# A change to a kernel

A Trainium2 kernel in raw Bass. Each change is traced through the code before it is run; then its result is given, and at the end why.

## The inputs

From the reference program:

~~~python
D_MODEL = 1024
BATCH = 1
SEQ = 512
DEPTH = 1
CONV_CH = D_MODEL
CONV_WIDTH = 31
N_HEADS = 16
HEAD_DIM = 64
ATTN_DIM = N_HEADS * HEAD_DIM
DILATION_GROUPS = ((128, 1), (512, 4), (2048, 16))
ATTN_BLOCK = 128
D_FF = 2816
FFN_CONV_WIDTH = 3
EPS = 1e-6
SPLITS = (2 * CONV_CH, 2 * CONV_CH + ATTN_DIM, 2 * CONV_CH + 2 * ATTN_DIM, 2 * CONV_CH + 3 * ATTN_DIM)
IN_COLS = 2 * CONV_CH + 3 * ATTN_DIM + 2 * D_MODEL
DEPTH_2 = 2
CHUNK = 64
Q_BLOCK = 128
N_MIXERS = 3
HEAD_DIM_2 = D_MODEL // N_HEADS
INNER = N_HEADS * HEAD_DIM_2
IDX_HEADS = 8
IDX_DIM = 64
TOPK_MAX = 256
DIFF_HEADS = N_HEADS // 2
DIFF_DIM = HEAD_DIM_2
ROPE_THETA = 10000.0
LN_EPS = 1e-5
RMS_EPS = 1e-5
ALPHA = (2.0 * DEPTH_2) ** 0.25
BETA = (8.0 * DEPTH_2) ** -0.25
A_IN = 4 * INNER + IDX_HEADS * IDX_DIM + IDX_HEADS + IDX_DIM
B_IN = 4 * INNER
C_IN = 4 * INNER
_drawn_inputs = setup_inputs
def setup_inputs(seed=0):
    out = dict(first_inputs(seed))
    for name, value in second_inputs(seed + 1).items():
        if name != "x":
            out[name + "_2"] = value
    return out
def setup_inputs(seed=0):
    import zlib
    import numpy as np
    out = dict(_drawn_inputs(seed))
    spreads = {}
    factors = {'gate_b': 8.0, 'conv_b': 3.847, 'q_norm_g': 3.914, 'k_norm_g': 3.407, 'ffn_conv_b': 3.867}
    for name, (base, spread) in spreads.items():
        noise = np.random.default_rng([zlib.crc32(name.encode()), seed]).standard_normal(out[name].shape)
        drawn = base * np.exp(spread * noise) if base else spread * noise
        out[name] = __import__('jax').numpy.asarray(drawn.astype(out[name].dtype))
    for name, factor in factors.items():
        out[name] = (out[name] * factor).astype(out[name].dtype)
    return out
~~~

## The kernel

This version passes the check below. Parts that the changes do not touch are left out, as marked.

~~~python
from contextlib import ExitStack
import math
import numpy as np
import concourse.bass as bass
from concourse import mybir
ALU = mybir.AluOpType
ACT = mybir.ActivationFunctionType
F32 = mybir.dt.float32
F32R = mybir.dt.float32r
I32 = mybir.dt.int32
P = 128
S = 512
D = 1024
KT = D // P
NT = S // P
HEADS = 16
PAIRS = HEADS // 2
# ... lines 18 to 22 left out
IDX_HEADS = 8
K_TOP = min(256, S // 4)
ALPHA = (2.0 * 2) ** 0.25
BIG = 1e30
# ... lines 27 to 32 left out
for _n, _w in (("norm1_g", KT), ("gate_b", 2 * KT), ("conv_w", KT * TAPS), ("conv_b", KT), ("conv_norm_g", KT),
               ("q_norm_g", 1), ("k_norm_g", 1), ("norm2_g", KT), ("ffn_w0", 2 * FT), ("ffn_w1", 2 * FT),
               ("ffn_w2", 2 * FT), ("ffn_b", 2 * FT), ("ln_g0", KT), ("ln_g1", KT), ("ln_b0", KT), ("ln_b1", KT),
               ("half", 2), ("one", 1)):
    VEC[_n] = (_at, _w)
# ... lines 38 to 65 stand in the diff
        ahead = 1 if n + 1 < len(GROUPS) else 0
        first = a + (1 if n else 0)
        for i in range(first, b + ahead):
            order += [("val", i), ("upgate", i)]
        order += [("down", n, c) for c in range(KT)]
    return order
def chunk_plan():
    plan = []
# ... lines 74 to 92 stand in the diff
def chunk_width(key):
    if key[0] == "down":
# ... lines 95 to 100 left out
class Engine:
# ... lines 102 to 107 left out
    def wait(self, tokens):
        for sem, value, at in tokens:
            self.time = max(self.time, at)
            if self.reached.get(sem.name, 0) < value:
                self.reached[sem.name] = value
                self.queue.append(lambda e, s=sem, v=value: e.wait_ge(s, v))
    def run(self, fn, after=(), cost=0.1):
# ... lines 115 to 117 left out
        self.queue.append(lambda e: fn(e).then_inc(self.sem, 1))
        return (self.sem, self.count, self.time + LAG)
    def silent(self, fn, after=(), cost=0.0):
# ... lines 121 to 133 left out
        self.pending = False
    def release(self, tokens):
        self.free = tokens
        self.pending = False
class Block:
    def __init__(self, nc, ctx, io):
# ... lines 140 to 144 left out
        def at(name, kib, shape, dt=F32):
            return nc.alloc_sbuf_tensor_at(name, [P] + shape, dt, offset=base + int(kib * K))
# ... lines 147 to 152 left out
        self.r0v = at("r0v", 76, [PAIRS, NT, P])
        self.r1 = at("r1", 92, [KT, S])
        self.r1v = at("r1v", 92, [PAIRS, NT, P])
        self.gates = at("gates", 108, [2 * KT, S])
# ... lines 157 to 160 left out
        self.qi_both = [[at(f"qi_both{c}{a}", 108 + 4 * c + 2 * a, [S], F32R) for a in range(2)] for c in range(4)]
        self.ki_both = at("ki_both", 124, [S], F32R)
# ... lines 163 to 168 stand in the diff
        self.a_lo = at("a_lo", 156, [KT, S], F32R)
        self.q_both = [[at(f"q_both{s}{a}", 140 + 8 * s + 2 * a, [S], F32R) for a in range(2)] for s in range(2)]
# ... lines 171 to 179 left out
        self.raw = [at(f"raw{s}", 180 + 2 * s, [S]) for s in range(2)]
# ... lines 181 to 184 left out
        self.half = [at(f"half{s}", 184 + 2 * s, [S]) for s in range(2)]
        self.cos = at("cos", 184, [S])
        self.sin = at("sin", 186, [S])
        self.alibi = [at(f"alibi{s}", 188 + 2 * s, [S]) for s in range(2)]
        self.stick = at("stick", 188, [1280])
        self.select = at("select", 188, [1280])
# ... lines 191 to 194 left out
        self.full = at("full", 199, [P], F32R)
        self.small = at("small", 199.5, [384])
# ... lines 197 to 202 stand in the diff
        self.sbank = psum[3:5]
        self.tbank = psum[5:7]
# ... lines 205 to 215 left out
        self.plan = chunk_plan()
# ... lines 217 to 222 left out
        self.n_filled = 0
# ... lines 224 to 227 left out
        self.beside = None
    def load(self, slot, out, in_, after=()):
# ... lines 230 to 236 left out
    def mm(self, out, lhsT, rhs, start, stop, after=(), signal=False, resumed=False):
        def fn(e):
            return e.matmul(out, lhsT, rhs, start=start, stop=stop, skip_group_check=resumed)
        cost = max(out.shape[-1], P) / 2400 * (1 if lhsT.dtype == F32R else 4)
        return self.pe.run(fn, after, cost) if signal else self.pe.silent(fn, after, cost)
    def turn(self, out, in_, ident, after=(), signal=False):
# ... lines 243 to 245 left out
    def a_op(self, out, in_, func, after=(), **kw):
        return self.act.run(lambda e: e.activation(out, in_, func, **kw), after, 0.07 + size(out) * 0.00086 + 0.09 * len(kw))
    def v_copy(self, out, in_, after=()):
        return self.dve.run(lambda e: e.tensor_copy(out, in_), after, 0.07 + size(out) * 0.0008)
    def v_tt(self, out, a, b, op, after=()):
# ... lines 251 to 256 left out
    def v_stt(self, out, a, s, b, op0, op1, after=()):
        return self.dve.run(lambda e: e.scalar_tensor_tensor(out, a, s, b, op0, op1), after, 0.07 + size(out) * 0.00115)
    def v_fill(self, out, value, after=()):
        return self.dve.run(lambda e: e.memset(out, value), after, 0.07 + size(out) * 0.0006)
    def p_tt(self, out, a, b, op, after=()):
        return self.pool.run(lambda e: e.tensor_tensor(out, a, b, op), after, 0.06 + size(out) * 0.00225)
    def p_ts(self, out, a, s1, s2, op0, op1, after=()):
        return self.pool.run(lambda e: e.tensor_scalar(out, a, s1, s2, op0, op1), after, 0.06 + size(out) * 0.0012)
    def tt(self, out, a, b, op, after=()):
        ready = through(after)
# ... lines 267 to 290 left out
        b.pending = True
        return b
    def acquire(self, b):
        self.need(lambda: not b.pending)
        self.pe.wait(b.free)
    def start(self, steps, time=None):
        self.resume(self.pe.time if time is None else time, steps)
    def resume(self, time, steps):
        self.now = time
        wait = next(steps, None)
        if wait is not None:
# ... lines 302 to 304 left out
    def pop(self):
        first = min(self.due, key=lambda d: d[0:2])
        self.due.remove(first)
        assert first[0] < self.pe.time + 200
        self.resume(first[0], first[2])
    def pace(self):
        while self.due and min(d[0] for d in self.due) <= self.pe.time:
            self.pop()
# ... lines 313 to 315 left out
    def got(self, table, key):
        self.need(lambda: key in table)
        return table[key]
    def know(self, table, key):
        while key not in table:
            yield 0.3
        return table[key]
# ... lines 323 to 325 left out
    def tick(self):
        self.pace()
        while self.beside is not None and self.dve.time < self.pe.time + 0.5:
            if self.aside() == "idle":
                break
    def aside(self):
        step = next(self.beside, "end")
        if step == "end":
            self.beside = None
        return step
    def drain_aside(self):
        while self.beside is not None:
            if self.aside() == "idle":
                self.pop()
    def streams(self):
# ... lines 341 to 354 left out
        after = [self.chunk_hi[c - 3], self.chunk_lo[c - 3]] if c >= 3 else []
# ... lines 356 to 367 left out
    def split(self, c, after):
        s = c % 3
        w = chunk_width(self.plan[c])
        raw, hi, lo = self.w_raw[c % 3][:, 0:w], self.w_hi[s][:, 0:w], self.w_lo[s][:, 0:w]
# ... lines 372 to 383 left out
        b.pending = True
# ... lines 385 to 391 left out
    def tiles(self, keys, hi, lo, ready, evict, n_k=KT):
        for key in keys:
            while key[0] in ("q", "k", "qa", "ka", "qb", "kb") and key[1] >= 2 and 2 * key[1] - 3 not in self.s_done:
                yield "idle"
            c = self.take(key)
            b = self.bank()
            b.open = True
            for k in range(n_k):
                last = k == n_k - 1
                tok = self.unit(c, b, k, hi, lo, ready, last)
                if last:
                    self.finish_tile(key, c, b, tok, evict)
                self.tick()
                yield
    def two_tiles(self, keys, hi, lo, ready, evict, n_k=KT, known=None):
        cs = [self.take(key) for key in keys]
        bs = []
        for key in keys:
            bs.append(self.bank())
            bs[-1].open = True
        for k in range(n_k):
            last = k == n_k - 1
            while known is not None and k not in known and self.in_heads:
                yield "idle"
            for key, c, b in zip(keys, cs, bs):
                tok = self.unit(c, b, k, hi, lo, ready, last)
                if last:
                    self.finish_tile(key, c, b, tok, evict)
                self.tick()
                yield
    def values(self, name, ready, v_all, out_ready, scale):
        banks = [self.psum[5], self.psum[6], self.psum[7], self.psum[2]]
        for half in range(2):
            for c4 in range(4):
                c = self.take((name, 4 * half + c4))
                wh, wl = self.w_hi[c % 3], self.w_lo[c % 3]
                for j in range(2):
                    k = 2 * c4 + j
                    cols = slice(j * S, (j + 1) * S)
                    last = k == KT - 1
                    for t in range(NT):
                        b = banks[t]
                        toks = slice(t * P, (t + 1) * P)
                        if k == 0:
                            self.acquire(b)
                            b.open = True
                        end = j == 1 and t == NT - 1
                        self.mm(b.ap[:, :], self.x_hi[:, k, toks], wh[:, cols], k == 0, False, ready(k) + [self.got(self.chunk_hi, c)])
                        self.mm(b.ap[:, :], self.x_lo[:, k, toks], wh[:, cols], False, False)
                        tok = self.mm(b.ap[:, :], self.x_hi[:, k, toks], wl[:, cols], False, last,
# ... lines 442 to 444 left out
                        if last:
                            b.open = False
                            self.pace()
                            out = v_all[:, 4 * half:4 * half + 4, t, :]
                            src = b.ap[:, :].rearrange("p (a d) -> p a d", a=4)
                            after = [tok] + out_ready()
                            if t % 2 and scale is None:
                                done = self.v_copy(out, src, after)
                            elif t % 2:
                                done = self.v_ts(out, src, scale[:, t:t + 1], None, ALU.mult, after=after)
                            elif scale is None:
                                done = self.a_op(out, src, ACT.Copy, after)
                            else:
                                done = self.a_op(out, src, ACT.Identity, after, scale=scale[:, t:t + 1])
                            b.release([done])
                            for p in range(4):
                                self.v_ready.setdefault(4 * half + p, []).append(done)
                        self.tick()
                        yield
    def column_sums(self, b, col, acc, start, last, after):
        for t in range(NT):
            tok = self.mm(b.ap[:, col + t:col + t + 1], acc[:, t * P:(t + 1) * P], self.ones, start and t == 0,
                          last and t == NT - 1, after if t == 0 else (), signal=last and t == NT - 1)
        return tok
    def rsqrt(self, m, y, t, ready):
        tok = self.v_ts(y.bitcast(I32), m.bitcast(I32), -0.5, MAGIC, ALU.mult, ALU.add, [ready])
        for _ in range(3):
            tok = self.v_tt(t, y, y, ALU.mult, [tok])
            tok = self.v_stt(t, t, -0.5, m, ALU.mult, ALU.mult, [tok])
            tok = self.v_stt(y, t, 1.5, y, ALU.add, ALU.mult, [tok])
        return tok
    def spread(self, b, y, after):
        for t in range(NT):
            tok = self.mm(b.ap[:, t * P:(t + 1) * P], y[:, t:t + 1].to_broadcast([P, P]), self.ident[:, :], t == 0,
# ... lines 479 to 483 left out
        tok = self.column_sums(b, 0, acc, True, True, ready)
        yield [tok]
        m, t = self.stat_m, self.stat_t
        tok = self.v_ts(m, b.ap[:, 0:NT], 1.0 / D, eps, ALU.mult, ALU.add, [tok])
        b.release([tok])
        tok = self.rsqrt(m, y, t, tok)
# ... lines 490 to 492 left out
    def parts(self, hi, lo, src, ready, after=(), scale=None):
        ready = list(ready) + list(after)
# ... lines 495 to 504 left out
    def stacked(self, tiles, src, ready, scale=1.0, low=None):
        ready = list(ready)
        yield ready
        own = [slice(0, 64), slice(64, 128)]
        his = [self.a_op(tiles[a][own[a], :], src[own[a], :], ACT.Copy, ready, scale=scale) for a in range(2)]
        toks = list(his)
        for a in range(2):
            yield [his[a]]
            hi = tiles[a][own[a], :]
            if low is not None:
                toks.append(self.load(f"both{a}", tiles[a][own[1 - a], :].bitcast(F32), hi.bitcast(F32), ready + [his[a]]))
            lo = tiles[a][own[1 - a], :] if low is None else low[own[a], :]
            toks.append(self.v_stt(lo, src[own[a], :], scale, hi.bitcast(F32), ALU.mult, ALU.subtract, ready + [his[a]]))
        return toks
    def stacked_pair(self, p, j, src, ready, scale=1.0):
        s = p % 2
        ready = list(ready) + (yield from self.slot_free(p))
        if j == 0:
            return (yield from self.stacked(self.q_both[s], src, ready, scale))
        return (yield from self.stacked(self.k_both[s], src, ready, scale, self.k_lo[s]))
# ... lines 525 to 551 left out
    def load_x(self, j, after=()):
        return self.load(f"x{j}", self.r1[:, 2 * j:2 * j + 2, :], self.io["x"][:, 2 * j:2 * j + 2, :], after)
    def first_norm(self):
# ... lines 555 to 566 left out
        tok = self.vec_in
        sums = {}
# ... lines 569 to 606 left out
    def hl(self, k):
        return self.x_lo[:, k, :]
    def pad(self, c):
# ... lines 610 to 629 left out
    def conv(self):
# ... lines 631 to 633 left out
        for c in range(KT):
# ... lines 635 to 651 left out
            done = self.v_tt(even, even, odd[:, :], ALU.add, last)
# ... lines 653 to 666 left out
        self.pad_free[c] = [done, self.conv_sq]
    def pad_known(self, c):
        while c not in self.pad_free:
            if c not in self.conv_done:
                self.aside()
            yield 0.6
        return self.pad_free[c]
# ... lines 674 to 679 left out
        after = [tok] + (yield from self.know(self.wide_ready, "h"))
# ... lines 681 to 688 left out
    def qk_evict(self, key, b, tok):
# ... lines 690 to 725 left out
        toks = {}
        for j in range(2):
            yield [wide_y[j]]
            b = yield from self.bank_soon()
            for t in range(NT):
                cols = slice(t * P, (t + 1) * P)
                tok = self.mm(b.ap[:, cols], self.tmp[j][:, cols], self.ident[:, :], t == 0, t == NT - 1, [wide_y[j]],
                              signal=t == NT - 1)
# ... lines 734 to 737 left out
        self.qk_ready[p] = toks[0] + toks[1]
# ... lines 739 to 744 left out
        toks[j] = yield from self.stacked_pair(p, j, r, [t])
    def slot_free(self, p):
        return (yield from self.know(self.s_done, 2 * p - 3)) if p >= 2 else []
    OFF = (0, 128, 384, 768)
    KOFF = (0, 512, 1024, 896)
    def score_tile(self, h, i, b, off, start, signal):
# ... lines 751 to 753 left out
        rows = slice(i * P, (i + 1) * P)
# ... lines 755 to 757 left out
    def soft_min(self, h, i, b, off, tok):
# ... lines 759 to 761 left out
        bias, ready = self.bias(h, i)
        src = b.ap[:, off:off + n]
# ... lines 764 to 772 left out
    def scores_a(self, h):
        b0, b1 = self.sbank
        self.pe.wait(self.got(self.qk_ready, h // 2))
# ... lines 776 to 793 left out
    def scores_b(self, h):
        b0 = self.sbank[0]
# ... lines 796 to 802 left out
        def steps():
# ... lines 804 to 812 left out
            for i in (0, 3, 1, 2):
                pr = self.prob[s][:, self.OFF[i]:self.OFF[i] + P * (i + 1)]
                ready[i] = self.p_ts(pr, pr, self.row_inv[s][:, i:i + 1], 0.0, ALU.mult, ALU.add, [inv, self.exps[h][i]])
            self.p_ready[h] = ready
        self.start(steps())
    def turn_keys(self, h, j, b, off, signal):
        ready = self.got(self.p_ready, h)
        for i in range(j, NT):
            src = self.prob[h % 2][:, self.OFF[i] + j * P:self.OFF[i] + (j + 1) * P]
            n = off + (i - j) * P
            tok = self.turn(b.ap[:, n:n + P], src, self.ident[:, :], [ready[i]], signal=signal and i == NT - 1)
# ... lines 824 to 830 stand in the diff
        t2 = self.v_tt(lo, b.ap[:, 0:n], hi.bitcast(F32), ALU.subtract, after + [t])
        b.release([t2])
        for j in js:
            self.pt_ready[(h, j)] = [t, t2]
    def turns_a(self, h):
        b0, b1 = self.tbank
        self.acquire(b0)
        k0 = self.turn_keys(h, 0, b0, 0, True)
        b0.pending = True
        self.start(self.turn_parts(h, b0, 0, 512, k0, (0,)))
        self.acquire(b1)
        self.turn_keys(h, 1, b1, 0, False)
        k1 = self.turn_keys(h, 3, b1, 384, True)
        b1.pending = True
        self.start(self.turn_parts(h, b1, 512, 512, k1, (1, 3)))
    def turns_b(self, h):
        b0 = self.tbank[0]
        self.acquire(b0)
        k2 = self.turn_keys(h, 2, b0, 0, True)
        self.t_done[h] = [k2]
        b0.pending = True
        self.start(self.turn_parts(h, b0, 1024, 256, k2, (2,)))
    def split_v(self, p, v_all):
        after = (yield from self.know(self.v_ready, p)) + self.pv_done.get(2 * p - 1, [])
        yield after
        his, toks = [], []
# ... lines 857 to 861 left out
        for hi, lo, src, t in his:
# ... lines 863 to 865 left out
    def weigh(self, h, hi, lo, ready, b):
        p, a = h // 2, h % 2
        self.acquire(b)
        self.pe.wait(self.got(self.v_split, p))
        order = (0, 1, 3, 2)
# ... lines 871 to 877 left out
        self.pv_done[h] = [tok]
        b.pending = True
        def steps():
            own = slice(64 * a, 64 * a + 64)
            other = slice(64 - 64 * a, 128 - 64 * a)
            half = self.half_o[a]
# ... lines 884 to 891 left out
            self.o_ready.setdefault(p, []).append(t2)
# ... lines 893 to 895 left out
    def fill(self, n):
        for _ in range(n):
            if next(self.dense, "end") in ("end", "idle"):
                return False
            self.n_filled += 1
        return True
    def ripe(self, tokens, banks):
# ... lines 903 to 924 stand in the diff
            if ask is None:
                del waiting[n]
    def reset_heads(self):
        self.qk_ready, self.s_done, self.t_done, self.pv_done = {}, {}, {}, {}
# ... lines 929 to 936 stand in the diff
            if all((h, j) in self.pt_ready for j in range(NT)) and h // 2 in self.v_split:
                return [t for j in range(NT) for t in self.pt_ready[(h, j)]] + self.v_split[h // 2]
        def weighing():
            for h in range(HEADS):
                if h % 2 == 0:
                    self.start(self.split_v(h // 2, v_all))
                yield lambda: (list(self.p_ready[h].values()) if h in self.p_ready else None, [t0, t1])
                self.turns_a(h)
                yield lambda: ([], [t0])
                self.turns_b(h)
                yield lambda: (weights(h), [self.obank])
                self.weigh(h, self.pt_hi, self.pt_lo, lambda j: self.got(self.pt_ready, (h, j)), self.obank)
# ... lines 949 to 962 stand in the diff
            self.alibi_in[h] = self.load(f"alibi{s}", self.alibi[s][:, :], self.io["alibi"][h], self.bias_used.get(h - 2, []))
    def first_mixers(self):
        self.glu_done, self.pad_free, self.conv_done = {}, {}, {}
        self.gate_slot, self.gate_ready, self.n_gates = {}, {}, 0
        self.v_ready = {}
        self.reset_heads()
        self.alibi_in = {}
        self.half_o = self.half
# ... lines 971 to 974 left out
        def ready(k):
            return self.h_ready[k]
        self.beside = self.conv()
        glu = [(n, c) for c in range(KT) for n in ("aval", "agate")]
        for _ in self.two_tiles(glu[0:2], self.h, self.hl, ready, self.glu_evict):
            pass
        for _ in self.tiles(glu[2:], self.h, self.hl, ready, self.glu_evict):
            pass
# ... lines 983 to 1012 stand in the diff
            yield 0.5
        self.os_ready[p] = yield from self.parts(self.x_hi[:, p, :], self.x_lo[:, p, :], self.r1[:, p, :], self.o_ready[p],
                                                 self.h_done)
    def attn_evict(self, key, b, tok):
        g = KT + key[1]
        after = [tok, (yield from self.know(self.gate_ready, g))]
        yield after
        gt = self.gates[:, self.gate_slot[g], :]
        t = self.v_stt(gt, gt, 1.0, b.ap[:, :], ALU.add, ALU.mult, after)
        b.release([t])
        self.y_b[key[1]] = t
    def first_out(self):
        x_in = [self.load_x(j, self.got(self.os_ready, 2 * j) + self.got(self.os_ready, 2 * j + 1)) for j in range(4)]
# ... lines 1026 to 1055 left out
        def conv_evict(key, b, tok):
            c = key[1]
            ga, gb = self.gates[:, self.gate_slot[c], :], self.gates[:, self.gate_slot[KT + c], :]
# ... lines 1059 to 1085 left out
        keys = [("out", c) for c in range(KT)]
        ready = lambda k: self.got(m_ready, k)
# ... lines 1088 to 1091 left out
    def feed_forward(self):
# ... lines 1093 to 1103 left out
        def up_evict(key, b, tok):
            kind, i = key
            gate = kind == "upgate"
# ... lines 1107 to 1132 left out
            toks = yield from self.parts(self.hid_hi[g % 2][:, j, :], self.hid_lo[g % 2][:, j, :], prod, [t2],
# ... lines 1134 to 1147 left out
        order = ffn_order()
        up_args = (lambda k: self.a_hi[:, k, :], lambda k: self.a_lo[:, k, :], lambda k: self.got(self.h2_ready, k), up_evict)
        for g, (a, e) in enumerate(GROUPS):
            lo_at = 0 if g == 0 else order.index(("down", g - 1, KT - 1)) + 1
            keys = order[lo_at:order.index(("down", g, 0))]
            if g == 0:
                for _ in self.two_tiles(keys[0:2], *up_args):
                    pass
                keys = keys[2:]
            for _ in self.tiles(keys, *up_args):
                pass
            keys = [("down", g, c) for c in range(KT)]
            args = (lambda k, g=g: self.hid_hi[g % 2][:, k, :], lambda k, g=g: self.hid_lo[g % 2][:, k, :],
                    lambda k, g=g: self.got(hid_ready, (g, k)), down_evict, e - a)
            if g == len(GROUPS) - 1:
                for _ in self.two_tiles(keys[0:2], *args):
                    pass
                keys = keys[2:]
            for _ in self.tiles(keys, *args):
# ... lines 1167 to 1173 stand in the diff
        yield [t]
        for q in range(rows // 32):
            a, o = 32 * q, 32 * (q ^ 1)
            moved = self.load(f"turn{j}", sh[a:a + 32, :], raw[o:o + 32, :], [t] + free + self.hid_used)
        t1 = self.v_stt(out[r, :], b.ap[r, :], scale, self.cos[r, :], ALU.mult, ALU.mult, [tok, t, self.cos_in] + free)
        b.release([t1])
        yield [moved, self.sin_in]
        t2 = self.p_tt(sh[r, :], sh[r, :], self.sin[r, :], ALU.mult, [moved, self.sin_in])
        yield [t1, t2]
        return self.v_tt(out[r, :], out[r, :], sh[r, :], ALU.add, [t1, t2])
# ... lines 1184 to 1204 stand in the diff
        hi = self.ki_both[0:64, :].bitcast(F32)
        t3 = self.v_tt(self.ki_lo[0:64, :], src, hi, ALU.subtract, [t, t1] + self.hid_used)
        t4 = self.v_tt(self.ki_lo[64:128, :], src, hi, ALU.subtract, [t, t1])
        self.rope_free[0] = [t2, t4]
        self.qi_ready["ki"] = [t1, t2, t3, t4]
    def index_weights(self, wcol, tw):
        yield [tw]
        wb = yield from self.bank_soon()
        for q in range(NT):
            done = self.turn(wb.ap[:, 64 * q:64 * q + 64], wcol[64:128, q * P:(q + 1) * P], self.ident[64:128, 64:128], [tw],
                             signal=q == NT - 1)
        yield [done]
        for q in range(NT):
            self.wi_ready = self.v_ts(self.wi[:, IDX_HEADS * q:IDX_HEADS * (q + 1)], wb.ap[:, 64 * q:64 * q + IDX_HEADS],
                                      IDX_HEADS ** -0.5, None, ALU.mult, after=[done])
        wb.release([self.wi_ready])
    SOFF = (None, 0, 256, 640)
    def index_scores(self):
        t0 = self.v_fill(self.score[:, :], 0.0, self.hid_used)
        for i in range(1, NT):
            a = self.SOFF[i] + P * i
            t0 = self.v_fill(self.score[0:64, a + 64:a + P], -BIG, [t0])
        tok = {i: t0 for i in range(1, NT)}
# ... lines 1228 to 1234 stand in the diff
            free = (yield from self.know(rel_free, n - 4)) if n >= 4 else []
            t = self.a_op(rel, b.ap[:, 0:w], ACT.Relu, [t] + free, scale=0.125)
            b.release([t])
            yield [t]
            acc = self.score[:, self.SOFF[i]:self.SOFF[i] + w]
# ... lines 1240 to 1262 stand in the diff
        for _ in range(K_TOP // 8):
            for i in (3, 2, 1):
# ... lines 1265 to 1279 left out
    def silu_gate(self, p, b, tok):
        g = self.r1[:, p, :]
        after = [tok] + self.x_ready[p]
# ... lines 1283 to 1285 left out
        t = self.v_stt(g, g, 1.0, b.ap[:, :], ALU.add, ALU.mult, [t, tok])
        b.release([t])
        self.gate_ready[p] = t
    def gated(self, p):
        o = self.r0[:, p, :]
        after = self.o_ready[p] + [(yield from self.know(self.gate_ready, p))]
        yield after
        t = self.tt(o, o, self.r1[:, p, :], ALU.mult, after)
        after = [t for j in (0, 1) for t in self.rope_free.get(j, [])] if p >= 6 else []
        toks = yield from self.parts(self.o_hi[:, p, :], self.o_lo[:, p, :], o, [t], after)
        self.os_ready[p] = toks
# ... lines 1297 to 1310 stand in the diff
            pass
        self.half_o = [self.ext[0], self.ext[0]]
        self.o_out = lambda p: (self.r0[:, p, :], self.v_split[p])
        self.finish = self.gated
        done = {}
        def evict(key, b, tok):
            kind, p = key
            if kind == "ga":
# ... lines 1319 to 1352 stand in the diff
    def mix_evict(self, key, b, t):
        c = key[1]
        su, sq, acc = self.ext[0][:, :], self.ext[1][:, :], self.ext[2][:, :]
        u = self.r0[:, c, :]
        t = self.v_stt(u, self.x_hi[:, c, :].bitcast(F32), 2.0 * ALPHA, b.ap[:, :], ALU.mult, ALU.add,
                       [t] + self.v_split[PAIRS - 1])
        b.release([t])
        t = self.v_stt(u, self.x_lo[:, c, :].bitcast(F32), 2.0 * ALPHA, u, ALU.mult, ALU.add, [t])
# ... lines 1361 to 1367 left out
        before = yield from self.know(self.u_sq, c - 1)
# ... lines 1369 to 1391 left out
        rb.pending = True
        nb = self.bank()
        nb.pending = True
# ... lines 1395 to 1424 left out
    def z_parts(self, s):
        b0, b1, b2 = self.z_banks[s]
        return {0: b0.ap[:, 0:512], 1: b1.ap[:, 0:384], 3: b1.ap[:, 384:512], 2: b2.ap[:, 0:256]}
    def z_tiles(self, h):
# ... lines 1429 to 1432 left out
        self.pe.wait(self.got(self.qk_ready, p) + [self.never_ready])
        toks = {}
        for j in (1, 3, 2, 0):
            if j != 3:
                self.acquire(banks[(0, 1, 2)[j]])
            rows, cols = slice(j * P, (j + 1) * P), slice(j * P, S)
# ... lines 1439 to 1448 left out
        for n, (o, src, t) in enumerate(zs):
# ... lines 1450 to 1460 left out
        after = [t3] + ((yield from self.know(self.sums_done, h - 1)) if h else [])
# ... lines 1462 to 1469 left out
    def stick_sums(self, h):
        z = self.z_parts(h % 2)
        banks = self.z_banks[h % 2]
        self.pe.wait(self.got(self.sp_ready, h) + self.z_read[h] + [self.tri_ready, self.full_ready])
        done = {}
# ... lines 1475 to 1511 left out
        after = [tok] + self.x_ready[p] + ([(yield from self.know(self.gate_ready, p - 2))] if p >= 2 else [])
# ... lines 1513 to 1526 left out
    def stick_mixer(self):
        self.v_ready, self.gate_ready = {}, {}
        self.reset_heads()
        self.sp_ready, self.sp_part, self.sums_done, self.z_read, self.a_ready = {}, {}, {}, {}, {}
        turned = [t for j in range(2) for t in self.rope_free[j]]
        self.rope_free = {}
# ... lines 1533 to 1543 left out
        def ready(k):
            return self.got(x_ready, k)
        def evict(key, b, tok):
            kind, p = key
            if kind == "gb":
                yield from self.stick_gate(p, b, tok)
                return
            j = 0 if kind == "qb" else 1
            done[(p, j)] = yield from self.stacked_pair(p, j, b.ap, [tok], 0.125 if j == 0 else 1.0)
            b.release(done[(p, j)])
            if (p, 0) in done and (p, 1) in done:
# ... lines 1555 to 1561 stand in the diff
        self.in_heads = True
# ... lines 1563 to 1569 stand in the diff
            for h in range(HEADS):
                if h % 2 == 0:
                    self.start(self.split_v(h // 2, self.r0v))
                yield lambda: (weights(h), self.z_banks[h % 2][0:1])
                self.stick_out(h)
                self.n_heads += 1
        def sums():
            for h in range(HEADS):
                yield lambda: (self.sp_ready[h] + self.z_read[h] if h in self.sp_ready else None, [])
                self.stick_sums(h)
        def zs():
            for h in range(HEADS):
                yield lambda: (self.qk_ready.get(h // 2) if h < 2 or h - 2 in self.pv_done else None, self.z_banks[h % 2])
                self.z_tiles(h)
# ... lines 1584 to 1590 stand in the diff
        self.ring = self.psum[0:3]
    def stick_out(self, h):
        self.weigh(h, self.pt_hi, self.pt_lo, lambda j: self.got(self.a_ready, h)[j], self.z_banks[h % 2][0])
# ... lines 1594 to 1626 left out
def fixed_inputs():
# ... lines 1628 to 1632 left out
    alibi = (slopes[:, None, None] * d[None].astype(np.float32) + off[None]).astype(np.float32)
    alibi = np.where(count[None] > 0, alibi, np.float32(BIG)).astype(np.float32)
# ... lines 1635 to 1643 left out
def weight_columns(key, inputs):
# ... lines 1645 to 1650 left out
    first = {"aval": (w_in, 0), "agate": (w_in, D), "q": (w_in, 2 * D), "k": (w_in, 3 * D),
# ... lines 1652 to 1660 left out
def pack_weights(inputs):
    plan = chunk_plan()
    out = np.zeros((len(plan), P, CHUNK), np.float32)
    for n, key in enumerate(plan):
        kind = key[0]
        if kind in ("v", "va", "vb"):
            w, a = {"v": (inputs["w_in"][0], 4 * D), "va": (inputs["w_in_a_2"][0], 2 * D), "vb": (inputs["w_in_b_2"][0], 2 * D)}[kind]
            half, c4 = key[1] // 4, key[1] % 4
# ... lines 1669 to 1702 left out
def kernel(**inputs):
# ... lines 1704 to 1706 left out
    alibi, matrices, rope = fixed_inputs()
# ... lines 1708 to 1722 left out
~~~

## The check

Each version is built for the chip and then run in the instruction-level simulator with its race detector on. The run must end, and the outputs must be finite and agree with the reference within bounds. A version can fail by a data race, a semaphore race, a deadlock, NaN or inf, wrong values, a read of memory that it has not written, or a refusal by the build. The simulator fills memory that was never written with NaN and refuses most reads of bytes that still belong to an earlier tile.

## Change 1, to the kernel above

~~~diff
--- before.py
+++ after.py
@@ -38,28 +38,18 @@
     _at += _w
 NVEC = _at
 MATS = {"ident": 0, "tri": P, "full": 2 * P}
+def head_order(q, k, gate, gates):
+    order, g = [], 0
+    for p, n in enumerate(gates):
+        order += [(q, p), (k, p)] + [(gate, g + j) for j in range(n)]
+        g += n
+    return order
 def gate_order():
-    order, g = [], 0
-    for p, n in ((2, 2), (3, 1), (4, 2), (5, 1), (6, 2), (7, 8)):
-        order += [("q", p), ("k", p)]
-        order += [("gate", g + j) for j in range(n)]
-        g += n
-    assert g == 2 * KT
-    return order
+    return head_order("q", "k", "gate", (2, 2, 1, 1, 1, 1, 1, 7))
 def dsa_order():
-    order = []
-    for p, g in ((2, 3), (3, None), (4, 4), (5, None), (6, 5), (7, None)):
-        if g is not None:
-            order.append(("ga", g))
-        order += [("qa", p), ("ka", p)]
-    return order + [("ga", 6), ("ga", 7)]
+    return head_order("qa", "ka", "ga", (1, 2, 0, 1, 0, 1, 1, 2))
 def stick_order():
-    order = []
-    for p in range(2, PAIRS):
-        order += [("qb", p), ("kb", p)]
-        if p >= 4:
-            order.append(("gb", p - 4))
-    return order + [("gb", p) for p in range(4, PAIRS)]
+    return head_order("qb", "kb", "gb", (1, 1, 0, 1, 1, 1, 1, 2))
 def ffn_order():
     order = []
     for n, (a, b) in enumerate(GROUPS):
@@ -74,19 +64,16 @@
     for c in range(KT):
         plan += [("aval", c), ("agate", c)]
     plan += [("v", c) for c in range(KT)]
-    plan += [("q", 0), ("k", 0), ("q", 1), ("k", 1)]
     plan += gate_order()
     plan += [("attn_out", c) for c in range(KT)]
     plan += [("conv_out", c) for c in range(KT)]
     plan += [("out", c) for c in range(KT)]
     plan += ffn_order()
-    plan += [("qi", c) for c in range(4)] + [("kiwi", 0)]
+    plan += [("kiwi", 0)] + [("qi", c) for c in range(4)]
     plan += [("va", c) for c in range(KT)]
-    plan += [("qa", 0), ("ka", 0), ("qa", 1), ("ka", 1)] + [("ga", c) for c in range(3)]
     plan += dsa_order()
     plan += [("out_a", c) for c in range(KT)]
     plan += [("vb", c) for c in range(KT)]
-    plan += [("qb", 0), ("kb", 0), ("qb", 1), ("kb", 1)]
     plan += stick_order()
     plan += [("out_b", c) for c in range(KT)]
     return plan
@@ -163,6 +150,7 @@
         self.ki_lo = at("ki_lo", 126, [S], F32R)
         self.score = at("score", 128, [1152])
         self.turned = [at(f"turned{s}", 136 + 2 * s, [S]) for s in range(2)]
+        self.idle = [at(f"idle{s}", a, [S]) for s, a in enumerate((156, 158, 160, 162, 164, 133))]
         self.pad_lo = at("pad_lo", 156, [4, S + PAD])
         self.pad_hi = at("pad_hi", 140 - 8.5, [4, S + PAD])
         self.a_hi = at("a_hi", 140, [KT, S], F32R)
@@ -197,6 +185,7 @@
         self.ext = [at(f"ext{s}", 201 + 2 * s, [S]) for s in range(3)]
         assert 207 * K <= 212832
         self.n_small = 0
+        self.rope_set = [(self.raw[j], self.turned[j], self.ext[1 + j]) for j in range(2)] + [self.idle[0:3], self.idle[3:6]]
         psum = [Bank(ctx.enter_context(nc.psum_tensor(f"bank{i}", [P, S], F32))) for i in range(8)]
         self.psum = psum
         self.ring = psum[0:7]
@@ -824,7 +813,9 @@
         return tok
     def turn_parts(self, h, b, a, n, tok, js):
         hi, lo = self.pt_hi[:, a:a + n], self.pt_lo[:, a:a + n]
-        after = [tok] + self.pv_done.get(h - 1, []) + self.pt_extra
+        after = [tok] + self.pv_done.get(h - 1, [])
+        if h == 0:
+            after += yield from self.pt_free()
         yield after
         t = self.a_op(hi, b.ap[:, 0:n], ACT.Copy, after)
         yield [t]
@@ -903,22 +894,26 @@
         if tokens is None or any(b.pending for b in banks):
             return math.inf
         return max([through(tokens)] + [through(b.free) for b in banks])
-    def weave(self, streams, share, slack):
-        self.n_filled = 0
+    def weave(self, streams, total=None, reserve=0, slack=0):
         self.n_heads = 0
+        first = share = None
         waiting = [(next(s), s) for s in streams]
         while waiting:
-            self.pace()
-            if self.n_filled < int(share * self.n_heads) - slack and self.fill(1):
+            self.tick()
+            if first is not None and self.n_filled < first + int(share * self.n_heads) - slack and self.fill(1):
                 continue
             times = [self.ripe(*ask()) for ask, _ in waiting]
             n = times.index(min(times))
             if times[n] > self.pe.time:
-                if self.n_filled < int(share * (self.n_heads + 1)) + slack and self.fill(1):
+                if (first is None or self.n_filled < first + int(share * (self.n_heads + 1)) + slack) and self.fill(1):
                     continue
                 if times[n] == math.inf:
-                    self.pop()
+                    if self.beside is None or self.aside() == "idle":
+                        self.pop()
                     continue
+            if first is None and total is not None:
+                first = self.n_filled
+                share = (total - reserve - first) / HEADS
             stream = waiting[n][1]
             ask = next(stream, None)
             waiting[n] = (ask, stream)
@@ -929,8 +924,7 @@
         self.qk_spread, self.qk_raw = {}, {}
         self.bias_used, self.p_ready, self.v_split, self.o_ready, self.half_free = {}, {}, {}, {}, {}
         self.exps, self.pt_ready, self.os_ready = {}, {}, {}
-        self.pt_extra = []
-    def heads(self, v_all, share, slack):
+    def heads(self, v_all, *amounts):
         b0, b1 = self.sbank
         t0, t1 = self.tbank
         def weights(h):
@@ -949,14 +943,18 @@
                 self.n_heads += 1
         def scoring():
             for h in range(HEADS):
-                yield lambda: (self.qk_ready.get(h // 2) if h < 2 or h - 2 in self.t_done else None, [b0, b1])
+                yield lambda: (self.may_score(h), [b0, b1])
                 self.before_scores(h)
                 self.scores_a(h)
                 yield lambda: ([], [b0])
                 self.scores_b(h)
         self.in_heads = True
-        self.weave([weighing(), scoring()], share, slack)
+        self.weave([weighing(), scoring()], *amounts)
         self.in_heads = False
+    def may_score(self, h):
+        bias = [self.bias(h, i)[1] for i in range(NT)]
+        if h // 2 in self.qk_ready and None not in bias and (h < 2 or h - 2 in self.t_done):
+            return [t for ts in bias for t in ts] + self.qk_ready[h // 2]
     def fetch_alibi(self, h):
         if h < HEADS and h not in self.alibi_in:
             s = h % 2
@@ -983,30 +981,28 @@
         self.ring = self.psum[0:2] + self.psum[3:5]
         for _ in self.values("v", ready, self.r1v, lambda: self.h_ready[KT - 1] + self.wide_ready["h"], self.h_inv):
             pass
+        def pads():
+            toks = []
+            for c in range(4):
+                toks += yield from self.pad_known(c)
+            return toks
         def evict(key, b, tok):
             return (self.gate_evict if key[0] == "gate" else self.qk_evict)(key, b, tok)
         def work():
-            order = [("q", 0), ("k", 0), ("q", 1), ("k", 1)] + gate_order()
-            yield from self.tiles(order, self.h, self.hl, ready, evict)
+            yield from self.tiles(gate_order(), self.h, self.hl, ready, evict)
             self.h_done = [self.chunk_done[self.n_used - 1]]
             yield from self.two_tiles([("attn_out", 0), ("attn_out", 1)], self.h, self.hl, lambda k: self.got(self.os_ready, k),
                                       self.attn_evict, KT, self.os_ready)
         self.ring = self.psum[0:3]
         self.dense = work()
-        self.fill(32)
-        for c in range(4):
-            pad = self.pad_known(c)
-            step = next(pad, None)
-            while step is not None:
-                if c in self.conv_done:
-                    self.pop()
-                step = next(pad, None)
-            self.pt_extra += self.pad_free[c]
-        self.bias = lambda h, i: (self.alibi[h % 2][:, 384 - P * i:S], [self.alibi_in[h]])
+        self.in_heads = True
+        self.n_filled = 0
+        self.pt_free = pads
+        self.bias = lambda h, i: (self.alibi[h % 2][:, 384 - P * i:S], [self.alibi_in[h]] if h in self.alibi_in else None)
         self.before_scores = lambda h: self.fetch_alibi(h + 1)
         self.o_out = lambda p: (self.r1[:, p, :], self.v_split[p])
         self.finish = self.first_o
-        self.heads(self.r1v, 13.3, 8)
+        self.heads(self.r1v, 32 * KT + 16, 12, 8)
         self.fill(1000)
     def first_o(self, p):
         while not self.h_done:
@@ -1167,7 +1163,7 @@
                 pass
             down_used[g] = [self.chunk_done[self.n_used - 1]]
     def rope(self, j, b, tok, scale, rows):
-        raw, sh, out = self.raw[j], self.turned[j], self.ext[1 + j]
+        raw, sh, out = self.rope_set[j]
         free = self.rope_free.get(j, [])
         r = slice(0, rows)
         t = self.a_op(raw[r, :], b.ap[r, :], ACT.Copy, [tok] + free, scale=scale)
@@ -1184,21 +1180,20 @@
     def index_evict(self, key, b, tok):
         kind, c = key
         if kind == "qi":
-            j = c % 2
-            if c >= 2:
-                yield from self.know(self.qi_ready, c - 2)
+            j = (1, 2, 3, 0)[c]
+            if j == 0:
+                yield from self.know(self.qi_ready, "ki")
             t = yield from self.rope(j, b, tok, 1.0, P)
-            toks = yield from self.stacked(self.qi_both[c], self.ext[1 + j], [t] + self.hid_used)
+            toks = yield from self.stacked(self.qi_both[c], self.rope_set[j][2], [t] + self.hid_used)
             self.rope_free[j] = toks
             self.qi_ready[c] = toks
             return
         wcol = self.rel[0]
         tw = self.a_op(wcol[64:128, :], b.ap[64:128, :], ACT.Copy, [tok])
         self.start(self.index_weights(wcol, tw), self.now)
-        yield from self.know(self.qi_ready, 2)
         t = yield from self.rope(0, b, tok, 1.0, 64)
         yield [t]
-        src = self.ext[1][0:64, :]
+        src = self.rope_set[0][2][0:64, :]
         t1 = self.a_op(self.ki_both[0:64, :], src, ACT.Copy, [t] + self.hid_used)
         t2 = self.a_op(self.ki_both[64:128, :], src, ACT.Copy, [t] + self.hid_used)
         yield [t1]
@@ -1228,7 +1223,6 @@
         t1 = self.v_fill(self.select[:, 0:P], 0.0)
         self.select_ready[0] = [self.v_fill(self.select[0:64, 64:P], BIG, [t1])]
         rel_free = {}
-        ki = self.got(self.qi_ready, "ki")
         def add(n, i, hd, b, t):
             w = P * (i + 1)
             rel = self.rel[n % 4][:, 0:w]
@@ -1240,23 +1234,27 @@
             c = IDX_HEADS * i + hd
             tok[i] = self.v_stt(acc, rel, self.wi[:, c:c + 1], acc, ALU.mult, ALU.add, [t, tok[i], self.wi_ready])
             rel_free[n] = [tok[i]]
-        n = 0
-        for hd in range(IDX_HEADS):
-            r = slice(64 * (hd % 2), 64 * (hd % 2) + 64)
-            qi = self.got(self.qi_ready, hd // 2)
-            for i in (3, 2, 1):
-                w = P * (i + 1)
-                b = self.sbank[n % 2]
-                self.acquire(b)
-                out, rows = b.ap[:, 0:w], slice(i * P, (i + 1) * P)
+        def ready(hd):
+            if hd // 2 in self.qi_ready and "ki" in self.qi_ready and self.wi_ready is not None:
+                return self.qi_ready[hd // 2] + self.qi_ready["ki"] + [self.wi_ready]
+        def products():
+            n = 0
+            for hd in range(IDX_HEADS):
+                r = slice(64 * (hd % 2), 64 * (hd % 2) + 64)
                 q = self.qi_both[hd // 2][hd % 2]
-                self.mm(out, q[:, rows], self.ki_both[:, 0:w], True, False, qi + ki)
-                t = self.mm(out, q[r, rows], self.ki_lo[r, 0:w], False, True, signal=True)
-                b.pending = True
-                self.start(add(n, i, hd, b, t))
-                n += 1
-                self.fill(1)
-        self.got(rel_free, n - 1)
+                for i in (3, 2, 1):
+                    w = P * (i + 1)
+                    b = self.sbank[n % 2]
+                    yield lambda: (ready(hd), [b])
+                    self.acquire(b)
+                    out, rows = b.ap[:, 0:w], slice(i * P, (i + 1) * P)
+                    self.mm(out, q[:, rows], self.ki_both[:, 0:w], True, False, ready(hd))
+                    t = self.mm(out, q[r, rows], self.ki_lo[r, 0:w], False, True, signal=True)
+                    b.pending = True
+                    self.start(add(n, i, hd, b, t))
+                    n += 1
+        self.weave([products()])
+        self.got(rel_free, 3 * IDX_HEADS - 1)
         self.score_done = tok
     def choose(self):
         tok = dict(self.score_done)
@@ -1297,14 +1295,14 @@
     def sparse_mixer(self):
         self.hid_used = [self.chunk_done[self.n_used - 1]]
         self.v_ready, self.gate_ready, self.select_ready = {}, {}, {}
-        self.rope_free, self.qi_ready = {}, {}
+        self.rope_free, self.qi_ready, self.wi_ready = {}, {}, None
         self.reset_heads()
         self.cos_in = self.load("cos", self.cos[:, :], self.io["rope"][0], self.hid_used)
         self.sin_in = self.load("sin", self.sin[:, :], self.io["rope"][1], self.hid_used)
         x_ready = self.x_ready
         def ready(k):
             return self.got(x_ready, k)
-        keys = [("qi", c) for c in range(4)] + [("kiwi", 0)]
+        keys = [("kiwi", 0)] + [("qi", c) for c in range(4)]
         for _ in self.two_tiles(keys[0:2], self.h, self.hl, ready, self.index_evict):
             pass
         for _ in self.tiles(keys[2:], self.h, self.hl, ready, self.index_evict):
@@ -1319,34 +1317,28 @@
                 yield from self.silu_gate(p, b, tok)
                 return
             j = 0 if kind == "qa" else 1
-            if p:
-                yield from self.know(done, (p - 1, j))
-            else:
-                yield from self.know(self.qi_ready, 3)
-                yield from self.know(self.qi_ready, "ki")
+            yield from (self.know(done, (p - 1, j)) if p else self.know(self.qi_ready, 0 if j else 3))
             t = yield from self.rope(j, b, tok, -0.125 if j == 0 else 1.0, P)
-            toks = yield from self.stacked_pair(p, j, self.ext[1 + j], [t])
+            toks = yield from self.stacked_pair(p, j, self.rope_set[j][2], [t])
             self.rope_free[j] = toks
             done[(p, j)] = toks
             if (p, 0) in done and (p, 1) in done:
                 self.qk_ready[p] = done[(p, 0)] + done[(p, 1)]
         def work():
             yield from self.values("va", ready, self.r0v, lambda: [], None)
-            yield from self.tiles([("qa", 0), ("ka", 0), ("qa", 1), ("ka", 1)] + [("ga", c) for c in range(3)] + dsa_order(),
-                                  self.h, self.hl, ready, evict)
+            yield from self.tiles(dsa_order(), self.h, self.hl, ready, evict)
             yield from self.two_tiles([("out_a", 0), ("out_a", 1)], lambda k: self.o_hi[:, k, :], lambda k: self.o_lo[:, k, :],
                                       lambda k: self.got(self.os_ready, k), self.mix_evict, KT, self.os_ready)
         self.begin_norm()
         self.dense = work()
         self.n_filled = 0
-        self.fill(16)
+        self.in_heads = True
+        self.pt_free = lambda: self.know(self.rope_free, 3)
         self.index_scores()
         self.beside = self.choose()
-        self.fill(120 - 40)
-        self.drain_aside()
-        self.bias = lambda h, i: (self.select[:, self.OFF[i]:self.OFF[i] + P * (i + 1)], self.select_ready[i])
+        self.bias = lambda h, i: (self.select[:, self.OFF[i]:self.OFF[i] + P * (i + 1)], self.select_ready.get(i))
         self.before_scores = lambda h: None
-        self.heads(self.r0v, 9.3, 6)
+        self.heads(self.r0v, 32 * KT + 16, 8, 6)
         self.fill(1000)
     def begin_norm(self):
         self.u_ready, self.u_sum, self.u_sq = {}, {}, {}
@@ -1555,7 +1547,7 @@
                 self.qk_ready[p] = done[(p, 0)] + done[(p, 1)]
         done = {}
         def work():
-            yield from self.tiles([("qb", 0), ("kb", 0), ("qb", 1), ("kb", 1)] + stick_order(), self.h, self.hl, ready, evict)
+            yield from self.tiles(stick_order(), self.h, self.hl, ready, evict)
             yield from self.two_tiles([("out_b", 0), ("out_b", 1)], lambda k: self.o_hi[:, k, :], lambda k: self.o_lo[:, k, :],
                                       lambda k: self.got(self.os_ready, k), self.mix_evict, KT, self.os_ready)
         self.begin_norm()
@@ -1563,7 +1555,7 @@
         for _ in self.values("vb", ready, self.r0v, lambda: [t for k in range(KT) for t in self.got(x_ready, k)], None):
             pass
         self.dense = work()
-        self.fill(32)
+        self.n_filled = 0
         self.act.silent(lambda e: e.add_instruction(mybir.InstLoadActFuncSet(
             act_func_set_id=EXP_AND_LN, name=self.nc.get_next_instruction_name(), engine=e.engine)))
         def outs():
@@ -1584,7 +1576,7 @@
         def weights(h):
             if h in self.a_ready and h // 2 in self.v_split:
                 return [t for ts in self.a_ready[h].values() for t in ts] + self.v_split[h // 2]
-        self.weave([outs(), sums(), zs()], 9.5, 5)
+        self.weave([outs(), sums(), zs()], 24 * KT + 16, 12, 8)
         self.in_heads = False
         self.fill(1000)
         self.settle()
~~~

### Trace

1. The hunks, in order.
- `head_order` builds the three orders with 16, 8 and 8 gates.
- `chunk_plan` follows these orders and moves `kiwi` before `qi`.
- `self.idle` is six 2 KiB tiles at 156, 158, 160, 162, 164 and 133 KiB. `rope_set` has four triples.
- `turn_parts` replaces `pt_extra` by `pt_free()` for h = 0.
- `weave` gets `total`, `reserve`, `slack`, runs `tick`, and may run `aside`.
- `may_score` gates scoring on the bias tokens.
- The first mixer drops `fill(32)` and its pad loop.
- `rope`, `index_evict` and the q/k evict use `rope_set`.
- The index products become a woven stream. The sparse and stick mixers drop their prefill, and `drain_aside` goes.

2. Orders and plan. Gate sums: 2+2+1+1+1+1+1+7 = 16 = 2·KT; 1+2+0+1+0+1+1+2 = 8; 1+1+0+1+1+1+1+2 = 8. The plan and `work()` call the same functions, and `kiwi` leads in both `plan` and `keys`. `pack_weights` walks `chunk_plan()`, so the columns follow the new order.

3. Totals for `weave`. First mixer: 32 tiles × 8 + 16 = 272 = 32·KT+16. Sparse: `values` yields 2·4·2·4 = 64, tiles 24·8 = 192, `two_tiles` 16, again 272. Stick: 24·8+16 = 208. All three agree. These numbers steer pace only.

4. Do the idle tiles meet live bytes? `score` is 1152·4 = 4608 B, 128 to 132.5 KiB; idle[5] is 133 to 135; `turned` starts at 136; `q_both` begins at 140. `a_lo` covers 156 to 172 and is a matmul operand of the feed-forward. The first write there is `a_op(raw[r, :], b.ap[r, :], ..., [tok] + free)`, whose `tok` is a later PE count. MATMULs complete in program order in the Trainium skill's TensorE page, so the older reads are over. The declarations of `rel`, `pt_hi` and `pt_lo` are left out. `turn_parts` waits on set 3 before it writes `pt_hi` and `pt_lo`, which fits pt over 156 to 166.

5. Which set does each tile take? `kiwi` 0, qi0 → 1, qi1 → 2, qi2 → 3, qi3 → 0 after `know(qi_ready, "ki")`. Then qa0 (set 0) waits for qi 3 and ka0 (set 1) for qi 0: `0 if j else 3` is right. Each key p then waits for `(p - 1, j)`. `rope_free[0] = [t2, t4]` covers t1 and t3, which precede them on the same ACT and DVE counts. Every reuse carries its `free` tokens.

6. `pt_free` in the sparse mixer names only `rope_free[3]`. Can set 2 (156, 158, 160) still be read when pt is written? The products wait on `ready(hd)`, that is `qi_ready[hd // 2]`. For hd = 2, `qi_ready[1]` holds exactly set 2's final tokens, waited on by PE. The turns of head 0 come later on PE, and pt waits for their `tok`. Set 2 is ordered through PE. Set 3 is ordered twice. idle[5] is last read by qi2's `stacked`, also waited on by PE at hd = 4; later writers of 133 to 135 in `gated` come behind head weighing.

7. `pt_free` in the first mixer. `pads` collects `pad_free[0..3]`, the same tokens as before. It runs in each of head 0's three `turn_parts`. Head 1 waits `pv_done[0]`, behind head 0's pt. `after += yield from` on a fresh list is legal. Could `pad_known` resume the conv generator inside itself? That needs `conv` to call `need` or `pop`; its body is left out. `aside` is called only while c is not in `conv_done`, so `beside` is not None then.

8. Removed pad loop: does a score buffer lose a wait? The old loop put its tokens only into `pt_extra`, used in `turn_parts`. Scores never waited for pads, and conv tiles 4 to 7 could already run beside heads. No instruction wait goes away with it.

9. Removed `drain_aside`: scoring must not read `select` early. `select_ready.get(i)` gives None until `choose` sets it, `may_score` then returns None, and `ripe` gives inf. When unripe, `weave` fills, runs `aside`, or pops. So `choose` is fully emitted before `scores_a(0)`, and the bias tokens are in the ask and in `soft_min`'s `ready`. For alibi, `alibi_in[h]` must exist; heads 2 and on come from `fetch_alibi(h + 1)`. The fetches of heads 0 and 1 are not printed, but the old lambda indexed them unconditionally.

10. Index products. `wi_ready` starts None and `ready(hd)` refuses until it is set. Banks are `sbank[n % 2]` = 3, 4; `values` uses 5, 6, 7, 2, and `acquire` waits on `pending`. Now fills may pass the 64 value units into `qa` tiles. Those need ring banks, and the heads also ran these tiles with sbank in use. Last n is 23 = 3·IDX_HEADS−1. `wcol = rel[0]`: the first Relu into it waits for PE's product, which waits for `wi_ready`, which follows the transposes. Closed.

11. Can the scheduler stick? Tiles with index ≥ 2 yield "idle" until `s_done[2p-3]`, for p = 2 `s_done[1]`. Heads 0 and 1 need only pair 0, which is filled first since `first is None` allows free filling. Every `wait` uses tokens already made, so the emission order is itself a valid order and no runtime cycle arises. `pop`'s assertion allows 200 µs, and `tick` keeps the side work near PE time.

12. Stick mixer. `zs` asks for `qk_ready.get(0)`, inf until filled. The values finish earlier in program text, and `rope_free[0]`, `[1]` still exist for `turned`. The table load now precedes the first q/k copies; Copy is present in every set by the ScalarE page. `stick_gate`'s body is mostly left out, though its `x_ready` and `gate_ready` waits are unchanged.

13. Slots `turn2` and `turn3` are new names for `load`. Its body is left out; the f-string names suggest slots made by name. Their four DMAs each are waited for through `moved`, and each set is used once.

14. Weighing. The riskiest new access is pt over idle sets 2 and 3, closed by `ready(hd)` on PE plus `know(self.rope_free, 3)`. Remaining doubt lies in unprinted address maps and in generator re-entry. No fault follows from the printed lines, so a pass is forecast.

Verdict before the run: it passes the check (chance of passing: 80 in 100).

### Result

The version read memory that it had not written, or went out of bounds.

~~~text
RuntimeError: Attempt to read data for sbuf tensor r0v_61 (id: 19) accessed memory that's potentially conflicting with
  - r0_60 (line 133, 
~~~

## Why change 1 failed

Another version passed the same check. Against the failing version:

~~~diff
--- before.py
+++ after.py
@@ -411,6 +411,7 @@
     def values(self, name, ready, v_all, out_ready, scale):
         banks = [self.psum[5], self.psum[6], self.psum[7], self.psum[2]]
         for half in range(2):
+            moved = []
             for c4 in range(4):
                 c = self.take((name, 4 * half + c4))
                 wh, wl = self.w_hi[c % 3], self.w_lo[c % 3]
@@ -446,8 +447,10 @@
                             else:
                                 done = self.a_op(out, src, ACT.Identity, after, scale=scale[:, t:t + 1])
                             b.release([done])
-                            for p in range(4):
-                                self.v_ready.setdefault(4 * half + p, []).append(done)
+                            moved.append(done)
+                            if t == NT - 1:
+                                for p in range(4):
+                                    self.v_ready[4 * half + p] = moved
                         self.tick()
                         yield
     def column_sums(self, b, col, acc, start, last, after):
~~~

The key `v_ready[p]` appears before its token list is complete. In `values`, each of the four token blocks (`t` = 0 to 3) is evicted separately. After the first one, `self.v_ready.setdefault(4 * half + p, []).append(done)` creates the key with one token of four. Then `self.tick()` and `yield` follow.

`split_v` waits in `know`, which tests only `key in table`, and then copies the list with `+ self.pv_done.get(...)`. If it resumes between blocks, it waits for one to three evictions and reads `r0v` blocks not yet written. Those bytes still belong to `r0`, the pair that the message names. The message is cut off before it names the reading instruction, but the repair changes only how `v_ready` is filled, and `split_v` is its only reader in the printed code.

Before the change, `fill(16)`, 24 `fill(1)` calls and `fill(120 - 40)` asked for far more than the 64 value units before `heads` started. Now `heads` can start with `values` unfinished.

In the repair, `moved = []` and `moved.append(done)` gather the tokens, and `if t == NT - 1:` publishes the keys only when all four exist. That cures it. The rule about foreign bytes is the checker's, and the need to wait for all four writers follows from the code. A chip would be harmed: the early split takes stale values for the missing blocks (not run).

The trace in hindsight. No step visited the hand-over from `values` to `split_v`. Step 3 counted the 64 value units and then said that the totals "steer pace only". Step 9 treated the removal of `drain_aside` as a question about `select` alone. It never listed what the removed fills had guaranteed: 16 plus 80 alone exceeds 64, so every `v_ready` list was full.

Step 10 asked whether fills might run past the 64 units, when the danger was `heads` starting before them. Step 11's "Every `wait` uses tokens already made" is true but proves only that nothing sticks. A waiter that copies a partial list waits for too little.

Step 14's "No fault follows from the printed lines" is false. The printed code showed this: `while key not in table`, the per-`t` `append`, the `yield` after each unit, and `self.start(self.split_v(h // 2, v_all))` run before the first ask of `weighing`. Step 12 was right that `vb` is exhausted first, and `v` likewise, so only `va` in `work()` is exposed.

To carry over. When a change removes a prefill or drain that ran a producer to its end before its consumers started, check every table polled by key presence: the key must appear only once all its tokens are in the list.
